# A change to a kernel

A Trainium2 kernel in raw Bass. Each change is traced through the code before it is run; then its result is given, and at the end why.

## The inputs

From the reference program:

~~~python
D_MODEL = 1024
BATCH = 1
SEQ = 512
DEPTH = 1
GRID_W = 64
NA_HEADS = 8
NA_HEAD_DIM = 64
NA_WIDTH = NA_HEADS * NA_HEAD_DIM
WIN_H_MAX = 8
WIN_W = 16
GLA_HEADS = 4
GLA_DK = 64
GLA_DV = 128
GLA_KEY_WIDTH = GLA_HEADS * GLA_DK
GLA_VAL_WIDTH = GLA_HEADS * GLA_DV
GLA_GATE_RANK = 16
GLA_GATE_NORMALIZER = 16.0
GLA_CHUNK = 64
MIX_WIDTH = NA_WIDTH + GLA_VAL_WIDTH
IN_SIZES = (NA_WIDTH, NA_WIDTH, NA_WIDTH, GLA_KEY_WIDTH, GLA_KEY_WIDTH, GLA_VAL_WIDTH, GLA_VAL_WIDTH, GLA_GATE_RANK, GLA_GATE_RANK)
IN_PROJ_WIDTH = sum(IN_SIZES)
N_GROUPS = 4
EXPERTS_PER_GROUP = 8
N_EXPERTS = N_GROUPS * EXPERTS_PER_GROUP
TOP_K_IN_GROUP = 2
D_FF_EXPERT = 512
RMS_EPS = 1e-6
kernel_name = 'hybrid_na_gla_hiermoe_encoder'
_drawn_inputs = setup_inputs
def setup_inputs(seed: int = 0) -> dict:
    key = jax.random.key(seed)
    ks = jax.random.split(key, 20)
    nrm = lambda k, shape, scale: jax.random.normal(k, shape, jnp.float32) * scale
    L = DEPTH
    return {
        'x': nrm(ks[0], (BATCH, SEQ, D_MODEL), 1.0),
        'norm_mix_g': 1.0 + nrm(ks[1], (L, D_MODEL), 0.01),
        'w_in': nrm(ks[2], (L, D_MODEL, IN_PROJ_WIDTH), D_MODEL ** -0.5),
        'w_g2_f': nrm(ks[3], (L, GLA_GATE_RANK, GLA_KEY_WIDTH), GLA_GATE_RANK ** -0.5),
        'b_g_f': nrm(ks[4], (L, GLA_KEY_WIDTH), 0.1),
        'w_g2_b': nrm(ks[5], (L, GLA_GATE_RANK, GLA_KEY_WIDTH), GLA_GATE_RANK ** -0.5),
        'b_g_b': nrm(ks[6], (L, GLA_KEY_WIDTH), 0.1),
        'gla_norm_g': 1.0 + nrm(ks[7], (L, GLA_DV), 0.01),
        'rpb': nrm(ks[8], (L, NA_HEADS, 2 * WIN_H_MAX - 1, 2 * WIN_W - 1), 0.02),
        'w_out': nrm(ks[9], (L, MIX_WIDTH, D_MODEL), MIX_WIDTH ** -0.5),
        'norm_ffn_g': 1.0 + nrm(ks[10], (L, D_MODEL), 0.01),
        'w_grp': nrm(ks[11], (L, D_MODEL, N_GROUPS), D_MODEL ** -0.5),
        'b_grp': nrm(ks[12], (L, N_GROUPS), 0.01),
        'w_exp': nrm(ks[13], (L, D_MODEL, N_EXPERTS), D_MODEL ** -0.5),
        'b_exp': nrm(ks[14], (L, N_EXPERTS), 0.01),
        'w_gate': nrm(ks[15], (L, N_EXPERTS, D_MODEL, D_FF_EXPERT), D_MODEL ** -0.5),
        'w_up': nrm(ks[16], (L, N_EXPERTS, D_MODEL, D_FF_EXPERT), D_MODEL ** -0.5),
        'w_down': nrm(ks[17], (L, N_EXPERTS, D_FF_EXPERT, D_MODEL), D_FF_EXPERT ** -0.5),
        'final_norm_g': 1.0 + nrm(ks[18], (D_MODEL,), 0.01),
    }
def setup_inputs(seed=0):
    import zlib
    import numpy as np
    out = dict(_drawn_inputs(seed))
    spreads = {}
    factors = {'norm_mix_g': 2.865,
     'b_g_f': 2.755,
     'gla_norm_g': 6.659,
     'rpb': 8.0,
     'norm_ffn_g': 3.817,
     'b_grp': 5.223,
     'b_exp': 5.499,
     'final_norm_g': 5.814}
    for name, (base, spread) in spreads.items():
        noise = np.random.default_rng([zlib.crc32(name.encode()), seed]).standard_normal(out[name].shape)
        drawn = base * np.exp(spread * noise) if base else spread * noise
        out[name] = __import__('jax').numpy.asarray(drawn.astype(out[name].dtype))
    for name, factor in factors.items():
        out[name] = (out[name] * factor).astype(out[name].dtype)
    return out
~~~

## The kernel

This version passes the check below. Parts that the changes do not touch are left out, as marked.

~~~python
from contextlib import ExitStack
import concourse.bass as bass
from concourse import mybir
ALU = mybir.AluOpType
ACT = mybir.ActivationFunctionType
AX = mybir.AxisListType
F32 = mybir.dt.float32
BF16 = mybir.dt.bfloat16
U32 = mybir.dt.uint32
I32 = mybir.dt.int32
P = 128
D = 1024
T = 512
TT = T // P
KC = D // P
# ... lines 16 to 29 left out
GLA_HEADS, DK, DV = 4, 64, 128
CHUNK = 64
NCH = T // CHUNK
HP = GLA_HEADS // 2
RANK = 16
GROUPS, PER_GROUP = 4, 8
EXPERTS = GROUPS * PER_GROUP
FF = 512
FC = FF // P
SLOTS = 64
RING = 3
UNITS = 11
SETS = 4
LAST = EXPERTS - 1
PIECES = 4
HALVED = range(25, LAST)
EPS = 1e-6
NEG = -1e30
LOWEST = -3e38
LG = 8 + EXPERTS
UNIT_BANKS = 2
GV_UNITS = range(1, 5)
X_PIECES = [(0, 1), (1, 2), (2, 4), (4, 6), (6, 8)]
LR_TURN = 3
GLA_BANK = [0] * 6 + [2, 3]
POOL_TILES = 2
Y_BANK = [7, 1]
SHARE_BANK = [0, 2, 5, 7, 3, 4, 1, 6]
# ... lines 58 to 65 stand in the diff
    return int(kib * 256)
def mixer_and_moe(nc, x, x_T, rpb, w_in, w_g2, b_g, gla_g, g_mix, w_out, g_ffn_T, w_r, b_r, w_gate, w_up, w_down, g_fin,
                  c_small, c_mask, c_scan, c_tok, out, limit=SLOTS):
    with ExitStack() as ctx:
        arena = ctx.enter_context(nc.sbuf_tensor("arena", [P, words(219)], F32))
        pbank = [ctx.enter_context(nc.psum_tensor(f"bank{i}", [P, 512], F32)) for i in range(8)]
        upper_b = ctx.enter_context(nc.sbuf_tensor("upper_b", [P, P], BF16))
        ones_b = ctx.enter_context(nc.sbuf_tensor("ones_b", [P, P], BF16))
        both_b = ctx.enter_context(nc.sbuf_tensor("both_b", [P, TT, EXPERTS], BF16))
        y_tok = nc.dram_tensor("y_tok", [2 * T * 2, D // 2], F32).ap()
        def sem(name):
            return ctx.enter_context(nc.semaphore(name))
        def at(kib, *shape):
            n = 1
            for s in shape:
                n *= s
            v = arena[:, words(kib):words(kib) + n]
            if len(shape) == 2:
                return v.rearrange("p (a b) -> p a b", b=shape[1])
            if len(shape) == 3:
                return v.rearrange("p (a b c) -> p a b c", b=shape[1], c=shape[2])
            return v
        hT = at(0, KC, T)
        w_buf = [at(16, KC, 512), at(32, KC, 512)]
        bias = at(48, NA_HEADS, 3, NKEY)
        na_v = at(72, 2 * BLOCKS - 1, 512)
        gz = at(78, 4, T)
        r_exp = at(203, TT, 512)
        gd = at(86, 4, T)
        na_q = at(86, PAIRS, T)
        gE = at(94, 4, T)
        na_k = at(94, PAIRS, T)
        x_raw = at(179, KC, T)
        gx = at(102, KC, T)
        ones_f = at(78, P)
        rstd_row, rstd_diag = at(72, T), at(74, TT, P)
        gb = at(102, 4, T)
        k_rows = at(102, 4, TT, P)
        q_rel = at(110, 4, T)
        rpb_run = at(118, NA_HEADS, RPB_RUN)
        k_rel = at(118, 4, T)
        o_junk = at(126, 16, DV)
        hT_cols = at(110, KC, T)
        k_dec = at(126, 4, T)
        o_rows = at(126, TT, 512)
        w_og = [at(102, KC // 4, D), at(179, KC // 4, D)]
        w_on = at(112, KC // 2, D)
        q_exp = at(134, 4, T)
# ... lines 114 to 120 stand in the diff
        gla_gb = at(163, DV)
        s_prev = at(163, 4, NCH, DV)
        yT = at(163, KC, T)
        gv = at(179, TT, 512)
        rg = at(187, TT, 512)
        junk = at(48, TT, D)
        h2_part = [[at(179 + 6 * t + 2 * i, D // 2).bitcast(BF16).rearrange("p (k q) -> p k q", k=KC) for i in range(3)]
                   for t in range(TT)]
        junk2 = at(209, D // 2)
        gq = at(195, HP, T)
        gk = at(199, HP, T)
        st = at(195, 16, P)
        mask = at(203, 3, NKEY)
        w_lr = at(206, KC, 2 * RANK)
        gfb = at(128, D)
        wr_sb = at(203, KC, LG)
        small = at(160, 768)
        pos = [0]
        def take(n):
            v = small[:, pos[0]:pos[0] + n]
            pos[0] += n
            return v
        ident, upper, causal, iota, iota1 = take(128), take(128), take(64), take(SLOTS), take(SLOTS)
        gmix, bg = take(8), take(4)
        b_r_sb = take(LG)
        gffn = take(KC)
        ssq, root, rstd = take(TT), take(TT), take(TT)
        dec = take(4 * NCH).rearrange("p (m n) -> p m n", m=4)
# ... lines 149 to 195 left out
        def down_unit(e):
            return at(unit_kib[(3 * e + 2) % UNITS], FC, D)
# ... lines 198 to 231 left out
        sumsq_done, ms_done, root_done, rstd_done = sem("sumsq_done"), sem("ms_done"), sem("root_done"), sem("rstd_done")
# ... lines 233 to 254 left out
        hi_done, rest_done, mid_done, parts_done = sem("hi_done"), sem("rest_done"), sem("mid_done"), sem("parts_done")
        h2T_done, h2T_act, h2T_vec, lg_done = sem("h2T_done"), sem("h2T_act"), sem("h2T_vec"), sem("lg_done")
        route_step, cdiff_done, cexp_done = sem("route_step"), sem("cdiff_done"), sem("cexp_done")
        first_picked, picked = sem("first_picked"), sem("picked")
        both_done, rank_mm_done = sem("both_done"), sem("rank_mm_done")
        most_done = sem("most_done")
        wg_in, wu_in = [sem(f"wg_in{i}") for i in range(SETS)], [sem(f"wu_in{i}") for i in range(SETS)]
        wd_in = [sem(f"wd_in{i}") for i in range(SETS)]
        last_gu_in, last_d_in = [sem(f"last_gu_in{i}") for i in range(PIECES)], [sem(f"last_d_in{i}") for i in range(2)]
        y_stored = [sem(f"y_stored{i}") for i in range(RING)]
        xt_done, xt_evicted, gu_done, sil_done = sem("xt_done"), sem("xt_evicted"), sem("gu_done"), sem("sil_done")
        hid_done, ht_done, ht_evicted, d_done, y_evicted = (sem("hid_done"), sem("ht_done"), sem("ht_evicted"),
                                                            sem("d_done"), sem("y_evicted"))
        pages_in, page_cleared = [sem(f"pages_in{t}") for t in range(TT)], sem("page_cleared")
        last_picked, share_done = sem("last_picked"), sem("share_done")
        rows_split, rows_summed, rows_joined, dest_done = sem("rows_split"), sem("rows_summed"), sem("rows_joined"), sem("dest_done")
        x2_done = sem("x2_done")
        res_done, out_stored = sem("res_done"), sem("out_stored")
        a_col = sem("a_col")
        a_T, a_copied, a_w, a_gu, a_sil, a_hid, a_d, a_acc, a_cw = (
            sem("a_T"), sem("a_copied"), sem("a_w"), sem("a_gu"), sem("a_sil"), sem("a_hid"), sem("a_d"), sem("a_acc"),
            sem("a_cw"))
        x_d = x.rearrange("b (t p) d -> (b t) p d", p=P)
        out_d = out.rearrange("b (t p) d -> (b t) p d", p=P)
        win_d = w_in.rearrange("l (k p) n -> (l p) k n", p=P)
        wout_d = w_out.rearrange("l (k p) n -> (l p) k n", p=P)
        wg_d = w_gate.rearrange("e p (k f) -> e p k f", k=KC)
        wu_d = w_up.rearrange("e p (k f) -> e p k f", k=KC)
        wd_d = w_down.rearrange("l e (h p c) d -> (l e) p h (c d)", h=2, c=2)
# ... lines 284 to 289 stand in the diff
        groups = [("lr", None, IN_LR), ("gv", 0, IN_GV), ("gqk", 1, IN_GQK), ("gr", 0, IN_GR),
                  ("nq", 1, IN_NQ), ("nk", 0, IN_NK), ("nv", 1, IN_NV)]
        @block.sync
        def _(sp):
            sp.dma_start(gmix, g_mix).then_inc(xw_in[0], 16)
            for c, (k0, k1) in enumerate(X_PIECES):
                sp.dma_start(x_raw[:, k0:k1], x_T[:, k0:k1]).then_inc(xw_in[c], 16)
                sp.dma_start(w_buf[0][:, k0:k1], win_d[:, k0:k1, IN_GV:IN_GV + 512]).then_inc(xw_in[c], 16)
                if k1 == 6:
                    sp.dma_start(w_lr, win_d[:, :, IN_LR:IN_LR + 2 * RANK]).then_inc(lr_in, 16)
            for t in range(TT):
                sp.dma_start(x1[:, t], x_d[t]).then_inc(x_in_sb[t], 16)
                if t == 0:
                    sp.dma_start(small[:, 0:448], c_small).then_inc(lr_in, 16)
            sp.dma_start(bg, b_g).then_inc(consts_in, 16)
            sp.dma_start(gE[:, 0], w_g2).then_inc(consts_in, 16)
            sp.dma_start(w_buf[1], win_d[:, :, IN_GQK:IN_GQK + 512]).then_inc(win_in[2], 16)
            for h in range(NA_HEADS):
                run = bass.AP(rpb.tensor, h * RPB_H * RPB_W, [[1, BLK_W], [RPB_W, ROWS], [1, RPB_RUN]])
                sp.dma_start(rpb_run[:, h], run).then_inc(bias_in, 16)
            sp.dma_start(mask.rearrange("p a b -> p (a b)"), c_mask).then_inc(bias_in, 16)
            sp.dma_start(scan_keep, c_scan).then_inc(late_in, 16)
            sp.dma_start(gla_gb, gla_g.broadcast_to((P, DV))).then_inc(late_in, 16)
            sp.dma_start(b_r_sb, b_r.broadcast_to((P, LG))).then_inc(late_in, 16)
            sp.dma_start(tok_c, c_tok).then_inc(late_in, 16)
            for g in range(3, 7):
                sp.wait_ge(unit_done, 1 + 4 * (g - 2))
                sp.dma_start(w_buf[groups[g][1]], win_d[:, :, groups[g][2]:groups[g][2] + 512]).then_inc(win_in[g], 16)
                if g == 4:
                    sp.wait_ge(st_zero, 1)
                    zeros = st[:, 0:D // P].rearrange("p a b -> p (a b)").unsqueeze(1).broadcast_to((P, TT, D))
                    sp.dma_start(y_tok_d[1].rearrange("t p d -> p t d"), zeros).then_inc(page_cleared, 16)
            sp.wait_ge(state_done, NCH - 1)
            sp.dma_start(w_og[0], wout_d[:, KC // 2:3 * KC // 4]).then_inc(wog_in, 16)
            sp.wait_ge(o_done, TT)
            sp.wait_ge(bias_done, 3 * NA_HEADS)
            sp.dma_start(w_og[1], wout_d[:, 3 * KC // 4:]).then_inc(wog_in, 16)
            sp.wait_ge(rg_done, TT)
            sp.dma_start(wr_sb, w_r).then_inc(g2_in, 16)
            sp.dma_start(gffn, g_ffn_T).then_inc(g2_in, 16)
            def flat(w):
                return w.rearrange("p k f -> p (k f)")
            def load_g(e):
                sp.dma_start(flat(gate_unit(e)), flat(wg_d[e])).then_inc(wg_in[e % SETS], 16)
            def load_u(e):
# ... lines 335 to 340 stand in the diff
            load_d(0)
            sp.wait_ge(yg_done, GLA_HEADS)
            sp.dma_start(w_on, wout_d[:, 0:KC // 2]).then_inc(wout_in, 16)
            sp.wait_ge(pv_done, 4 * PAIRS)
            sp.wait_ge(og_done, 2 * TT)
            load_g(1)
            load_u(1)
            load_d(1)
            load_g(2)
            sp.dma_start(up_unit(3)[:, halves[1]], wu_d[3][:, halves[1]]).then_inc(wu_in[3], 16)
            def load_over_residual(t):
                ks = slice(2 * t, 2 * t + 2)
                sp.wait_ge(h2T_done, t + 1)
# ... lines 354 to 359 stand in the diff
            load_u(2)
            sp.dma_start(up_unit(3)[:, halves[0]], wu_d[3][:, halves[0]]).then_inc(wu_in[3], 16)
# ... lines 362 to 371 stand in the diff
                    load_g(e)
                sp.wait_ge(d_done, e - 3)
                if e in HALVED:
                    for ks, landed_in in ((halves[0], wg_in), (halves[1], wu_in)):
                        sp.dma_start(gate_unit(e)[:, ks], wg_d[e][:, ks]).then_inc(landed_in[e % SETS], 16)
                        sp.dma_start(up_unit(e)[:, ks], wu_d[e][:, ks]).then_inc(landed_in[e % SETS], 16)
                else:
                    load_u(e)
                sp.wait_ge(gu_done, e - 2)
                load_d(e)
            sp.wait_ge(d_done, LAST - 3)
            for part in range(PIECES):
                ks = slice(part * KC // PIECES, (part + 1) * KC // PIECES)
                sp.dma_start(gate_unit(LAST)[:, ks], wg_d[LAST][:, ks]).then_inc(last_gu_in[part], 16)
                sp.dma_start(up_unit(LAST)[:, ks], wu_d[LAST][:, ks]).then_inc(last_gu_in[part], 16)
            sp.wait_ge(gu_done, LAST - 2)
            for h in range(2):
                sp.dma_start(down_unit(LAST)[:, 2 * h:2 * h + 2].rearrange("p c d -> p (c d)"),
                             wd_d[LAST][:, h]).then_inc(last_d_in[h], 16)
            sp.wait_ge(d_done, EXPERTS - 2)
            sp.dma_start(gfb, g_fin.broadcast_to((P, D))).then_inc(gf_in, 16)
            for i in range(RING):
                sp.wait_ge(y_stored[i], 16 * len(range(i, LAST, RING)))
            for t in range(TT):
                for k in (1, 0):
                    sp.dma_start(got[k][:, t], y_tok_d[k, t]).then_inc(pages_in[t], 16)
            sp.wait_ge(most_done, 1)
            general = sp.value_load(most[0:1, 0:1], min_val=0, max_val=T)
            with sp.If(general > limit):
                sp.wait_ge(d_done, EXPERTS)
                with sp.Fori(0, EXPERTS) as e:
# ... lines 403 to 405 left out
                    sp.dma_start(down_unit(LAST).rearrange("p (h c) d -> p h (c d)", h=2), wd_d[e]).then_inc(a_w, 16)
# ... lines 407 to 417 left out
        def _(pe):
# ... lines 419 to 641 left out
            def x1_T(t):
# ... lines 643 to 648 left out
                mm.then_inc(h2T_done, 1)
# ... lines 650 to 689 left out
            def pick_rows(e, t0, t1):
# ... lines 691 to 694 left out
                for t in range(t0, t1):
                    if e == 0:
                        pe.wait_ge(parts_done, 2 * (t + 1))
                    for k in range(KC):
                        for i in range(3):
                            mm = pe.matmul(pbank[3][:, k * SLOTS:(k + 1) * SLOTS], h2_part[t][i][:, k], pick[e % RING][:, t],
# ... lines 701 to 708 left out
            def residual_rows(t, half):
                for i in range(3):
                    pe.matmul(pbank[SHARE_BANK[2 * t + half]][:], ident_b,
                              h2_part[t][i][:, halves[half]].rearrange("p k q -> p (k q)"), start=(i == 0), stop=False)
            def gate_up(e):
                pe.wait_ge(xt_evicted, e + 1)
                if e < LAST:
                    pe.wait_ge(wg_in[e % SETS], landed(e, 32, 64))
                    if e not in HALVED:
                        pe.wait_ge(wu_in[e % SETS], landed(e, 32, 32))
                for k in range(KC):
                    if e in HALVED and k == KC // 2:
                        pe.wait_ge(wu_in[e % SETS], landed(e, 32, 32))
                    if e == LAST and k == KC - KC // PIECES:
                        last_hot_T()
                        for half in range(2):
                            residual_rows(0, half)
                    if e == LAST and k % (KC // PIECES) == 0:
                        pe.wait_ge(last_gu_in[k // (KC // PIECES)], 32)
                    for half in range(2):
                        cols = slice(half * 256, (half + 1) * 256)
                        both = pbank[e % RING][64 * half:64 * half + 64, :].rearrange("p (g f) -> p g f", g=2)
                        if not wrapped(e):
                            mm = pe.matmul(both, xT[:, k], gate_and_up(e, k, cols), start=(k == 0), stop=(k == KC - 1))
                        else:
                            pe.matmul(both[:, 0], xT[:, k], gate_unit(e)[:, k, cols], start=(k == 0), stop=False)
                            mm = pe.matmul(both[:, 1], xT[:, k], up_unit(e)[:, k, cols], start=False, stop=(k == KC - 1))
                    if e == 0 and k == KC // 2 - 1:
                        mm.then_inc(gu_half_done, 1)
                mm.then_inc(gu_done, 1)
            def hidden_T(e):
                pe.wait_ge(hid_done, e + 1)
                pe.nop(nofuse=True)
                for cc in range(2):
                    mm = pe.transpose(pbank[4][:, cc * P:(cc + 1) * P], hid[e % RING][:, cc:256:2], ident)
                mm.then_inc(ht_done, 1)
# ... lines 745 to 751 stand in the diff
                    for half in range(2):
                        mm = pe.matmul(pbank[5 + e % RING][64 * half:64 * half + 64, :], hidT[:, kc % 2, kc // 2],
                                       down_unit(e)[:, kc, half * 512:(half + 1) * 512],
                                       start=(kc == 0), stop=(kc == FC - 1))
                mm.then_inc(d_done, 1)
            def destinations():
                pe.wait_ge(rows_split, 1)
                for k in range(2):
                    for t in range(TT):
                        for half in range(2):
                            mm = pe.matmul(pbank[7][64 * half:64 * half + 64, 0:5 * EXPERTS], by_slot[k][:, t],
                                           by_expert[k][:, t].rearrange("p a e -> p (a e)"),
                                           start=(k == 0 and t == 0), stop=(k == 1 and t == TT - 1))
                mm.then_inc(rows_summed, 1)
            pe.wait_ge(x1_done, 2 * TT - 1)
            ranks(0, 2)
            router(2, range(0, KC // 2))
            x1_T(3)
            router(2, range(KC // 2, KC))
            router(3)
            pick_rows(0, 0, 1)
            ranks(2, 3)
            pick_rows(0, 1, 2)
            keep_clock(5)
            ranks(3, 4)
            pick_rows(0, 2, 3)
            keep_clock(2)
            pick_rows(0, 3, 4)
# ... lines 780 to 820 left out
            with pe.If(general > limit):
                for t in range(TT):
                    for g in range(2):
                        if 2 * t + g >= 1:
                            pe.wait_ge(a_copied, 2 * t + g)
                        for k in range(4):
                            for i in range(3):
                                mm = pe.matmul(pbank[0][:, k * P:(k + 1) * P], h2_part[t][i][:, 4 * g + k], ident_b,
# ... lines 829 to 831 left out
                with pe.Fori(0, EXPERTS) as e:
                    pe.wait_ge(a_w, 48 * e + 48)
                    for t in range(TT):
# ... lines 835 to 846 left out
                        for half in range(2):
                            for k in range(FC):
                                mm = pe.matmul(pbank[4 + half][:], g_hidT[:, k], down_unit(LAST)[:, k, half * 512:(half + 1) * 512],
# ... lines 850 to 853 left out
        def _(act):
            def scaled_copy(dst, src, scale):
                return nc.scalar.activation(dst, src, ACT.Identity, scale=scale)
            for t in range(TT):
                act.wait_ge(x_in_sb[t], 16)
                nc.scalar.activation(junk[:, t], x1[:, t], ACT.Square, accum_out=ssq[:, t:t + 1]).then_inc(sumsq_done, 1)
# ... lines 860 to 895 left out
            for t in range(TT):
                act.wait_ge(unit_done, 10 + t)
                nc.scalar.copy(rg[:, t], pbank[(9 + t) % 2][:])
                nc.scalar.activation(r_exp[:, t], pbank[(9 + t) % 2][:], ACT.Exp, scale=-1.0).then_inc(unit_evicted, 1)
            act.wait_ge(decay_exps, 6)
            for m in range(4):
                act.wait_ge(kT_done, m + 1)
                nc.scalar.copy(k_rows[:, m].rearrange("p t j -> p (t j)"), pbank[6 + m % 2][:]).then_inc(k_rows_done, 1)
# ... lines 904 to 906 left out
            for par in range(2):
                for c in range(2):
                    nc.scalar.copy(st[64 * c:64 * c + 64, par * 8:par * 8 + 8, 64 * c:64 * c + 64],
# ... lines 910 to 917 left out
            for m in range(4):
                act.wait_ge(unit_done, 18 + m)
                nc.scalar.copy(na_k[:, m].rearrange("p (w r) -> p w r", r=ROWS),
# ... lines 921 to 932 left out
            def v_evict(b):
                act.wait_ge(unit_done, 22 + b)
                nc.scalar.copy(na_v[:, 2 * b], pbank[(21 + b) % 2][:]).then_inc(unit_evicted, 1)
# ... lines 936 to 943 left out
            for h in range(GLA_HEADS):
                act.wait_ge(yg_done, h + 1)
                nc.scalar.copy(yT[:, 4 + h], pbank[6 + h % 2][:]).then_inc(yg_evicted, 1)
# ... lines 947 to 951 left out
            for i in range(2, NU + 4):
                if i - 2 < NU:
                    u = i - 2
                    act.wait_ge(pT_done, u + 1)
                    if u >= 2:
                        act.wait_ge(pv_done, u - 1)
                    nc.scalar.copy(probsT[u % 2].rearrange("p a b -> p (a b)"), pbank[6][:]).then_inc(pT_evicted, 1)
                if i < NU:
                    na_exp(i)
                if i >= 4 and (i - 4) % BLOCKS == BLOCKS - 1:
                    pair = (i - 4) // BLOCKS
                    act.wait_ge(pv_done, i - 3)
                    nc.scalar.copy(yT[:, pair].rearrange("p (r w) -> p w r", w=GRID_W),
                                   pbank[Y_BANK[pair % 2]][:].rearrange("p (w r) -> p w r", r=ROWS)).then_inc(yn_evicted, 1)
            def square(t, half):
                act.wait_ge(x1_done, 2 * t + half + 1)
                act.wait_ge(sumsq_done, TT + 2 * t + half)
                nc.scalar.activation(junk2, x1[:, t, half * 512:(half + 1) * 512], ACT.Square, scale=D ** -0.5,
                                     accum_out=ssq2[:, t, half:half + 1]).then_inc(sumsq_done, 1)
            def square_root(t):
                act.wait_ge(ms_done, TT + t + 1)
                nc.scalar.activation(root2[:, t:t + 1], ssq2[:, t, 0:1], ACT.Sqrt).then_inc(root_done, 1)
            def x1_T_evict(t):
                act.wait_ge(h2T_done, t + 1)
                if t >= 2:
                    act.wait_ge(lg_done, t - 1)
                nc.scalar.copy(hT2[t % 2][:, 0:4].rearrange("p a b -> p (a b)"), pbank[4][:]).then_inc(h2T_act, 1)
            def hi(t, half):
                act.wait_ge(x1_done, 2 * t + half + 1)
# ... lines 981 to 987 stand in the diff
            hi(0, 1)
            square(0, 1)
            mid(0, 1)
            square_root(0)
            hi(1, 0)
            square(1, 0)
            mid(1, 0)
            hi(1, 1)
            x1_T_evict(0)
            square(1, 1)
            mid(1, 1)
            square_root(1)
            hi(2, 0)
            square(2, 0)
            mid(2, 0)
            x1_T_evict(1)
            hi(2, 1)
            square(2, 1)
            mid(2, 1)
            square_root(2)
            x1_T_evict(2)
            hi(3, 0)
            square(3, 0)
            mid(3, 0)
            hi(3, 1)
            square(3, 1)
            mid(3, 1)
            x1_T_evict(3)
            square_root(3)
            act.wait_ge(cdiff_done, 1)
            nc.scalar.activation(gexp, gexp, ACT.Exp).then_inc(cexp_done, 1)
            act.wait_ge(cdiff_done, 2)
            nc.scalar.activation(eexp, ediff, ACT.Exp).then_inc(cexp_done, 1)
            nc.scalar.activation(oroot[:, 0, 0:1], oss[:, 0, 0:1], ACT.Silu)
            def silu(e):
                act.wait_ge(gu_done, e + 1)
                if e == 0:
                    act.wait_ge(rows_joined, 1)
                nc.scalar.activation(hid[e % RING], pbank[e % RING][:, 0:256], ACT.Silu,
                                     scale=rstd_slot[:, e:e + 1]).then_inc(sil_done, 1)
            def hidden_T_evict(e):
                act.wait_ge(ht_done, e + 1)
                nc.scalar.copy(hidT.rearrange("p c h t -> p (c h t)"), pbank[4][:, 0:256]).then_inc(ht_evicted, 1)
            for e in range(EXPERTS):
                silu(e)
                if e == LAST:
                    act.wait_ge(xt_done, EXPERTS + 1)
                    nc.scalar.copy(last_pick.rearrange("p t q -> p (t q)"), pbank[3][:]).then_inc(last_picked, 1)
                hidden_T_evict(e)
            nc.scalar.activation(oroot[:, 0, 0:1], oss[:, 0, 0:1], ACT.Sqrt)
            act.wait_ge(most_done, 1)
            general = act.value_load(most[0:1, 0:1], min_val=0, max_val=T)
            with act.If(general > limit):
# ... lines 1041 to 1046 left out
                with act.Fori(0, EXPERTS) as e:
                    for t in range(TT):
# ... lines 1049 to 1052 left out
                        nc.scalar.copy(g_hidT.rearrange("p a b -> p (a b)"), pbank[3][:]).then_inc(a_copied, 1)
            for t in range(TT):
                act.wait_ge(x2_done, 2 * (t + 1))
                nc.scalar.activation(junk3[:, t], x2[:, t], ACT.Square, accum_out=ssq3[:, t:t + 1]).then_inc(sumsq_done, 1)
                act.wait_ge(ms_done, 2 * TT + t + 1)
                nc.scalar.activation(root3[:, t:t + 1], ssq3[:, t:t + 1], ACT.Sqrt).then_inc(root_done, 1)
                if t < POOL_TILES:
                    act.wait_ge(rstd_done, 2 * TT + t + 1)
                    act.wait_ge(sumsq_done, 3 * TT + t + 1)
                    nc.scalar.activation(junk3[:, t], x2[:, t], ACT.Identity, scale=rstd3[:, t:t + 1]).then_inc(xr_done, 1)
        @block.vector
        def _(dve):
            def tt(out_, a, b, op):
                return nc.vector.tensor_tensor(out_, a, b, op)
# ... lines 1067 to 1072 left out
            for t in range(TT):
                dve.wait_ge(sumsq_done, t + 1)
# ... lines 1075 to 1083 left out
            tt(lr, pbank[0][:], rstd_row, ALU.mult).then_inc(unit_evicted, 1)
# ... lines 1085 to 1099 left out
            for d in range(2):
                ref = CHUNK // 2 - 1 if d == 0 else CHUNK // 2
                tt(gd_n[:, d * half:(d + 1) * half], gb_n[:, d * half:(d + 1) * half], spread(gb_n, d, ref),
# ... lines 1103 to 1109 left out
            tt(per_dir(q_rel), per_dir(gE), same_dirs(gq), ALU.mult).then_inc(q_rel_done, 1)
            dve.wait_ge(decay_exps, 2)
            for d in range(2):
                tt(gd_n[:, d * half:(d + 1) * half], spread(gb_n, d, CHUNK - 1 if d == 0 else 0),
                   gb_n[:, d * half:(d + 1) * half], ALU.subtract).then_inc(d3_done, 1)
            dve.wait_ge(decay_exps, 6)
            tt(per_dir(q_exp), per_dir(gz), same_dirs(gq), ALU.mult).then_inc(q_exp_done, 1)
            for t in range(TT):
# ... lines 1118 to 1122 left out
                tt(rg[:, t], rg[:, t], r_exp[:, t], ALU.mult).then_inc(r_step, 1)
# ... lines 1124 to 1126 left out
                tt(rv, rv, gain, ALU.mult).then_inc(rg_done, 1)
# ... lines 1128 to 1173 left out
            tt(wr_sb, wr_sb, gffn.unsqueeze(2).broadcast_to((P, KC, LG)), ALU.mult).then_inc(router_ready, 1)
            dve.wait_ge(bias_done, 3 * NA_HEADS)
            def scale_probs(u):
# ... lines 1177 to 1179 left out
                tt(probs[u % 4], probs[u % 4], rsum[:, u].unsqueeze(2).broadcast_to((P, 2, NKEY)), ALU.mult).then_inc(p_scaled, 1)
            for i in range(NU + 5):
# ... lines 1182 to 1186 left out
                if i % 2 == 0 and i >= 6:
# ... lines 1188 to 1190 left out
                    tt(xv, xv, pbank[GLA_BANK[j]][:], ALU.add).then_inc(og_added, 1)
                if i < NU:
# ... lines 1193 to 1196 left out
                    for par in range(2):
                        tt(probs[i % 4][:, par], pbank[2 + 2 * (i % 2) + par][:, 0:NKEY], bias[:, 2 * pair + par, BIAS_VAR[b]],
# ... lines 1199 to 1220 left out
            def route_experts(t0, t1):
                n = t1 - t0
                ts = slice(t0, t1)
                then(tt(gout[:, ts], iota[:, 0:GROUPS].unsqueeze(1).broadcast_to((P, n, GROUPS)),
# ... lines 1225 to 1236 left out
                for k in range(2):
                    m = tt(hot[k][:, ts], iota[:, 0:EXPERTS].unsqueeze(1).broadcast_to((P, n, EXPERTS)),
                           eidx[:, ts, k:k + 1].broadcast_to((P, n, EXPERTS)), ALU.is_equal)
                then(m)
                tt(both_b[:, ts], hot[0][:, ts], hot[1][:, ts], ALU.add).then_inc(both_done, n)
            def first_slots(t0, t1):
# ... lines 1243 to 1246 left out
                then(tt(code[:, ts], incl[:, ts], both_b[:, ts], ALU.mult))
                tt(pick[0][:, ts], iota1.unsqueeze(1).broadcast_to((P, n, SLOTS)), code[:, ts, 0:1].broadcast_to((P, n, SLOTS)),
                   ALU.is_equal).then_inc(first_picked, 1)
            def split_rstd():
                tt(gexp, lg[:, :, 0:GROUPS], gtop[:, :, 0:1].broadcast_to((P, TT, GROUPS)), ALU.subtract).then_inc(cdiff_done, 1)
                tt(ediff, etop[:, :, 1:2], etop[:, :, 0:1], ALU.subtract).then_inc(cdiff_done, 1)
                then(nc.vector.tensor_copy(rstd_part[0], rstd2))
                then(tt(rstd_rest[0], rstd2, rstd_part[0], ALU.subtract))
                then(nc.vector.tensor_copy(rstd_part[1], rstd_rest[0]))
                then(tt(rstd_rest[1], rstd_rest[0], rstd_part[1], ALU.subtract))
                then(nc.vector.tensor_copy(rstd_part[2], rstd_rest[1]))
                then(nc.vector.tensor_copy(eid, eidx[:, :, 0:2]))
            dve.wait_ge(og_added, 2 * TT)
            def residual(t, half):
                dve.wait_ge(wo_done, 2 * t + half + 1)
                xv = x1[:, t, half * 512:(half + 1) * 512]
                tt(xv, xv, pbank[2 * (t % 2) + half][:], ALU.add).then_inc(x1_done, 1)
            def mean_square(t):
                dve.wait_ge(sumsq_done, TT + 2 * (t + 1))
                nc.vector.scalar_tensor_tensor(ssq2[:, t, 0:1], ssq2[:, t, 0:1], EPS, ssq2[:, t, 1:2], ALU.add,
                                               ALU.add).then_inc(ms_done, 1)
            def inverse_root(t):
                dve.wait_ge(root_done, TT + t + 1)
                nc.vector.reciprocal(rstd2[:, t:t + 1], root2[:, t:t + 1]).then_inc(rstd_done, 1)
            def x1_T_evict(t):
                dve.wait_ge(h2T_done, t + 1)
                if t >= 2:
                    dve.wait_ge(lg_done, t - 1)
# ... lines 1275 to 1302 stand in the diff
            residual(3, 0)
# ... lines 1304 to 1313 stand in the diff
            route_experts(2, 3)
            route_groups(3, 4)
            route_experts(3, 4)
            first_slots(2, 3)
            first_slots(3, 4)
            split_rstd()
            def pick_slots(e):
                nc.vector.tensor_tensor(pick[e % RING], iota1.unsqueeze(1).broadcast_to((P, TT, SLOTS)),
                                        code[:, :, e:e + 1].broadcast_to((P, TT, SLOTS)), ALU.is_equal).then_inc(picked, 1)
            def slots_and_weights():
                for k in range(2):
                    then(tt(prod, hot[k], code, ALU.mult))
                    then(nc.vector.tensor_reduce(rank[:, :, k:k + 1], prod, AX.X, ALU.add))
                for k in range(2):
                    tt(by_slot[k], iota1.unsqueeze(1).broadcast_to((P, TT, SLOTS)),
                       rank[:, :, k:k + 1].broadcast_to((P, TT, SLOTS)), ALU.is_equal)
                    for i in range(3):
                        tt(by_expert[k][:, :, 2 + i], hot[k], rstd_part[i].unsqueeze(2).broadcast_to((P, TT, EXPERTS)), ALU.mult)
                    nc.vector.tensor_scalar(by_expert[k][:, :, 1], hot[k], row_odd, None, ALU.mult)
                tt(later, eid[:, :, 0:1], eid[:, :, 1:2], ALU.is_gt)
                then(tt(sooner, eid[:, :, 0:1], eid[:, :, 1:2], ALU.is_lt))
                nc.vector.scalar_tensor_tensor(page[:, :, 0:1], later, float(2 * T // 256), row_lo, ALU.mult, ALU.add)
                then(nc.vector.scalar_tensor_tensor(page[:, :, 1:2], later, float(-2 * T // 256), row_hi, ALU.mult, ALU.add))
                for k in range(2):
                    m = tt(by_expert[k][:, :, 0], hot[k], page[:, :, k:k + 1].broadcast_to((P, TT, EXPERTS)), ALU.mult)
                m.then_inc(rows_split, 1)
                dve.wait_ge(rank_mm_done, 4)
                nc.vector.tensor_reduce(most, pbank[1][:, TT * EXPERTS:(TT + 1) * EXPERTS], AX.X, ALU.max).then_inc(most_done, 1)
            def weights():
# ... lines 1343 to 1346 left out
                then(tt(eden, eden, gsum, ALU.mult))
                then(nc.vector.reciprocal(comb[:, :, 0:1], eden))
                then(tt(comb[:, :, 1:2], comb[:, :, 0:1], eexp, ALU.mult))
                tt(part, comb, later.broadcast_to((P, TT, 2)), ALU.mult)
                then(tt(comb_by, comb, sooner.broadcast_to((P, TT, 2)), ALU.mult))
                tt(comb_by[:, :, 0:1], comb_by[:, :, 0:1], part[:, :, 1:2], ALU.add)
                then(tt(comb_by[:, :, 1:2], comb_by[:, :, 1:2], part[:, :, 0:1], ALU.add))
            def rows_T_evict(e):
                dve.wait_ge(xt_done, e + 1)
                tt(xT, pbank[3][:].rearrange("p (k t) -> p k t", k=KC), gffn.unsqueeze(2).broadcast_to((P, KC, SLOTS)),
# ... lines 1357 to 1380 left out
            def join_destinations():
# ... lines 1382 to 1387 left out
                tt(tab_f, tab_f, pbank[7][:, EXPERTS:2 * EXPERTS], ALU.add).then_inc(rows_joined, 1)
# ... lines 1389 to 1402 left out
            def final_norm(t):
                dve.wait_ge(sumsq_done, 3 * TT + t + 1)
# ... lines 1405 to 1414 left out
            with dve.If(general > limit):
                dve.wait_ge(d_done, EXPERTS)
                for t in range(TT):
                    x2_by_chunk = x2[:, t].rearrange("p (k q) -> p k q", k=KC)
                    nc.vector.tensor_scalar(g_cw[:, t], hot[0][:, t], comb[:, t, 0:1], None, ALU.mult).then_inc(a_cw, 1)
                    tt(x2_by_chunk, h2_part[t][0], h2_part[t][1], ALU.add).then_inc(a_cw, 1)
# ... lines 1421 to 1423 left out
                    tt(x2_by_chunk, x2_by_chunk, h2_part[t][2], ALU.add).then_inc(a_cw, 1)
# ... lines 1425 to 1457 left out
        def _(pool):
            pool.wait_ge(row_copied, 1)
            for k in range(KC):
                nc.gpsimd.tensor_tensor(hT[:, k], gx[:, k], rstd_row, ALU.mult).then_inc(hT_done, 1)
            pool.wait_ge(bias_in, 16 * NA_HEADS + 16)
            for h in range(NA_HEADS):
                for v in range(3):
                    u0 = WIN_W - v * WIN_W // 2
                    first = rpb_run[:, h, RPB_RUN - 1 - u0:RPB_RUN - u0]
                    run = bass.AP(first.tensor, first.offset, [first.ap[0], [-1, KEY_W], [-RPB_W, ROWS]])
                    nc.gpsimd.tensor_tensor(bias[:, h, v].rearrange("p (j r) -> p j r", r=ROWS), run,
                                            mask[:, v].rearrange("p (j r) -> p j r", r=ROWS), ALU.add).then_inc(bias_done, 1)
            pool.wait_ge(bias_done, 3 * NA_HEADS)
            pool.wait_ge(decay_exps, 2)
            pool.wait_ge(unit_evicted, 9)
            def per_dir(v):
                return v.rearrange("p (d m) t -> p d (m t)", d=2)
            keys = gk.rearrange("p m t -> p (m t)").unsqueeze(1).broadcast_to((P, 2, HP * T))
            nc.gpsimd.tensor_tensor(per_dir(k_rel), per_dir(gz), keys, ALU.mult).then_inc(k_rel_done, 1)
            pool.wait_ge(decay_exps, 3)
            nc.gpsimd.tensor_tensor(per_dir(k_dec), per_dir(gE), keys, ALU.mult).then_inc(k_dec_done, 1)
            pool.wait_ge(q_exp_done, 1)
            pool.wait_ge(k_dec_done, 1)
            nc.gpsimd.memset(st, 0.0).then_inc(st_zero, 1)
            pool.wait_ge(scores_done, 2)
            pool.wait_ge(hT_done, KC)
            for k in range(KC):
                nc.gpsimd.tensor_copy(hT_cols[:, k].rearrange("p (w r) -> p w r", r=ROWS),
                                      hT[:, k].rearrange("p (r w) -> p w r", w=GRID_W)).then_inc(cols_done, 1)
# ... lines 1487 to 1493 stand in the diff
            for e in range(LAST):
                pool.wait_ge(y_evicted, e + 1)
                nc.gpsimd.indirect_dma_start(y_tok, bass.IndirectOffsetOnAxis(ap=tab_u[:, e:e + 1], axis=0), y_sb[e % RING], None,
                                             bounds_check=last_row, oob_is_err=False).then_inc(y_stored[e % RING], 16)
            pool.wait_ge(gf_in, 16)
            for t in range(POOL_TILES):
                pool.wait_ge(xr_done, t + 1)
                nc.gpsimd.tensor_tensor(res[:, t], junk3[:, t], gfb, ALU.mult).then_inc(res_pool, 1)
def constants():
    import numpy as np
    c = np.zeros((P, 448), np.float32)
    c[:, 0:128] = np.eye(P)
    c[:, 128:256] = np.triu(np.ones((P, P)))
    j, i = np.meshgrid(np.arange(P) % CHUNK, np.arange(CHUNK), indexing="ij")
    c[:, 256:320] = j <= i
    c[:, 320:384] = np.arange(SLOTS)
    c[:, 384:448] = np.arange(1, SLOTS + 1)
    mask = np.full((P, 3, KEY_W, ROWS), NEG, np.float32)
    for var, b in enumerate((0, 1, BLOCKS - 1)):
        for wl in range(BLK_W):
            w = b * BLK_W + wl
            s = min(max(w - WIN_W // 2, 0), GRID_W - WIN_W) - KEY_START[b]
            mask[wl * ROWS:(wl + 1) * ROWS, var, s:s + WIN_W] = 0
    scan = np.ones((P, T), np.float32)
    scan[:, ::CHUNK] = 0
    tok = np.zeros((P, 2 * TT + 2), np.float32)
    tok[:, 0:TT] = np.arange(TT) - 4 * T // 256
# ... lines 1521 to 1562 left out
~~~

## The check

Each version is built for the chip and then run in the instruction-level simulator with its race detector on. The run must end, and the outputs must be finite and agree with the reference within bounds. A version can fail by a data race, a semaphore race, a deadlock, NaN or inf, wrong values, a read of memory that it has not written, or a refusal by the build. The simulator fills memory that was never written with NaN and refuses most reads of bytes that still belong to an earlier tile. The race detector takes semaphore waits and drains, with what follows from them, as order. Queue order serves between TensorE's matmuls and transposes, except in the row-tile case below; on another engine it does not order a compute instruction's write after an earlier compute instruction's read, whatever the distance. It also counts as data races, when nothing orders them, two engines on one PSUM bank and 32-partition quadrant, reads included; two matmuls from different row tiles of one tiling mode into one bank and quadrant; and two Pool instructions in which different Q7 cores both read or both write the same 16 partitions, the cores being counted from each operand's start partition. A wait on an engine's compute instruction covers its earlier compute instructions. Most reads of SBUF or PSUM bytes last written under another tensor's name are refused, padding included.

## Change 1, to the kernel above

~~~diff
--- before.py
+++ after.py
@@ -58,8 +58,8 @@
 IN_NQ, IN_NK, IN_NV, IN_GQK, IN_GV, IN_GR, IN_LR = 0, 512, 1024, 1536, 2048, 2560, 3072
 def unit_bank(n):
     return 2 + n - GV_UNITS[0] if n in GV_UNITS else n % UNIT_BANKS
-def landed(e, of_halved, of_3):
-    return sum(of_halved if n in HALVED else of_3 if n == 3 else 16 for n in range(e % SETS, e + 1, SETS))
+def landed(e, of_halved, of_3, of_2=16):
+    return sum(of_halved if n in HALVED else of_3 if n == 3 else of_2 if n == 2 else 16 for n in range(e % SETS, e + 1, SETS))
 def ff_chunk(k):
     return slice(256 * (k // 2) + k % 2, 256 * (k // 2) + 256, 2)
 def words(kib):
@@ -114,7 +114,7 @@
         scan_keep = at(140, T)
         probs = [at(134 + 2 * i, 2, NKEY) for i in range(4)]
         hT2 = [at(136 + 4 * i, KC, P) for i in range(2)]
-        rest2 = [at(128 + 4 * i, KC, P) for i in range(2)]
+        last_rest = at(204.5, KC, P)
         lr = at(142, T)
         probsT = [at(142, 4, P), at(195, 4, P)]
         x1 = at(144, TT, D)
@@ -284,6 +284,8 @@
         y_tok_d = y_tok.rearrange("(k t p h) d -> k t p (h d)", k=2, t=TT, h=2)
         def x1_by_chunk(t):
             return x1[:, t].rearrange("p (k q) -> p k q", k=KC)
+        def rest_of(t):
+            return x1_by_chunk(t) if t < TT - 1 else last_rest
         halves = [slice(0, KC // 2), slice(KC // 2, KC)]
         all_k = slice(0, KC)
         block = ctx.enter_context(nc.Block())
@@ -335,6 +337,8 @@
                 sp.dma_start(flat(up_unit(e)), flat(wu_d[e])).then_inc(wu_in[e % SETS], 16)
             def load_d(e):
                 sp.dma_start(down_unit(e).rearrange("p (h c) d -> p h (c d)", h=2), wd_d[e]).then_inc(wd_in[e % SETS], 16)
+            def load_half_d(e, h):
+                sp.dma_start(flat(down_unit(e)[:, 2 * h:2 * h + 2]), wd_d[e][:, h]).then_inc(wd_in[e % SETS], 16)
             sp.wait_ge(unit_done, 25)
             load_g(0)
             load_u(0)
@@ -354,6 +358,7 @@
                 sp.wait_ge(parts_done, 2 * (t + 1))
                 sp.wait_ge(sumsq_done, TT + 2 * (t + 1))
                 sp.dma_start(gate_unit(3)[:, ks], wg_d[3][:, ks]).then_inc(wg_in[3], 16)
+            load_half_d(2, 0)
             load_over_residual(0)
             load_over_residual(1)
             sp.wait_ge(wo_done, 2 * TT)
@@ -362,10 +367,10 @@
             load_over_residual(2)
             load_over_residual(3)
             sp.wait_ge(lg_done, TT)
-            load_d(2)
+            load_half_d(2, 1)
             for h in range(2):
                 sp.wait_ge(gu_done if h else gu_half_done, 1)
-                sp.dma_start(down_unit(3)[:, 2 * h:2 * h + 2].rearrange("p c d -> p (c d)"), wd_d[3][:, h]).then_inc(wd_in[3], 16)
+                load_half_d(3, h)
             for e in range(4, LAST):
                 sp.wait_ge(gu_done, e - 3)
                 if e not in HALVED:
@@ -745,7 +750,7 @@
             def down(e):
                 pe.wait_ge(ht_evicted, e + 1)
                 if e < LAST:
-                    pe.wait_ge(wd_in[e % SETS], landed(e, 16, 32))
+                    pe.wait_ge(wd_in[e % SETS], landed(e, 16, 32, 32))
                 for kc in range(FC):
                     if e == LAST and kc % 2 == 0:
                         pe.wait_ge(last_d_in[kc // 2], 16)
@@ -981,7 +986,7 @@
                 nc.scalar.copy(h2_part[t][0][:, halves[half]], x1_by_chunk(t)[:, halves[half]]).then_inc(hi_done, 1)
             def mid(t, half):
                 act.wait_ge(rest_done, 2 * t + half + 1)
-                nc.scalar.copy(h2_part[t][1][:, halves[half]], rest2[t % 2][:, halves[half]]).then_inc(mid_done, 1)
+                nc.scalar.copy(h2_part[t][1][:, halves[half]], rest_of(t)[:, halves[half]]).then_inc(mid_done, 1)
             hi(0, 0)
             square(0, 0)
             mid(0, 0)
@@ -1275,28 +1280,27 @@
                 nc.vector.tensor_copy(hT2[t % 2][:, 4:8].rearrange("p a b -> p (a b)"), pbank[5][:]).then_inc(h2T_vec, 1)
             def rest(t, half):
                 dve.wait_ge(hi_done, 2 * t + half + 1)
-                if t >= 2:
-                    dve.wait_ge(parts_done, 2 * (t - 2) + half + 1)
-                tt(rest2[t % 2][:, halves[half]], x1_by_chunk(t)[:, halves[half]], h2_part[t][0][:, halves[half]],
+                if t < TT - 1:
+                    dve.wait_ge(sumsq_done, TT + 2 * t + half + 1)
+                    dve.wait_ge(h2T_done, t + 1)
+                tt(rest_of(t)[:, halves[half]], x1_by_chunk(t)[:, halves[half]], h2_part[t][0][:, halves[half]],
                    ALU.subtract).then_inc(rest_done, 1)
             residual(0, 0)
-            rest(0, 0)
             residual(0, 1)
-            rest(0, 1)
             residual(1, 0)
             mean_square(0)
-            rest(1, 0)
             inverse_root(0)
             residual(1, 1)
             x1_T_evict(0)
-            rest(1, 1)
+            rest(0, 0)
+            rest(0, 1)
             mean_square(1)
             residual(2, 0)
-            rest(2, 0)
             inverse_root(1)
             x1_T_evict(1)
+            rest(1, 0)
+            rest(1, 1)
             residual(2, 1)
-            rest(2, 1)
             route_groups(0, 2)
             mean_square(2)
             route_experts(0, 2)
@@ -1304,10 +1308,12 @@
             x1_T_evict(2)
             rest(3, 0)
             inverse_root(2)
+            rest(2, 0)
             residual(3, 1)
             first_slots(0, 2)
             rest(3, 1)
             x1_T_evict(3)
+            rest(2, 1)
             mean_square(3)
             route_groups(2, 3)
             inverse_root(3)
@@ -1487,7 +1493,7 @@
             for t in range(TT):
                 for half in range(2):
                     pool.wait_ge(mid_done, 2 * t + half + 1)
-                    nc.gpsimd.tensor_tensor(h2_part[t][2][:, halves[half]], rest2[t % 2][:, halves[half]],
+                    nc.gpsimd.tensor_tensor(h2_part[t][2][:, halves[half]], rest_of(t)[:, halves[half]],
                                             h2_part[t][1][:, halves[half]], ALU.subtract).then_inc(parts_done, 1)
             last_row = EXPERTS * SLOTS - 1
             pool.wait_ge(dest_done, 1)
~~~

### Trace

1. Hunks in the diff's order.
- `landed` gains `of_2=16`, the amount for expert 2.
- `rest2` (two 4 KiB buffers at 128 and 132) goes. `last_rest` is added at 204.5, shape KC by P.
- `rest_of(t)` gives `x1_by_chunk(t)` for t = 0..2 and `last_rest` for t = 3.
- `load_half_d(e, h)` is added. It writes half of a down unit and adds 16 to `wd_in[e % SETS]`.
- `load_half_d(2, 0)` goes in front of `load_over_residual(0)`. `load_d(2)` becomes `load_half_d(2, 1)`. Expert 3's halves use the helper.
- `down(e)` waits for `landed(e, 16, 32, 32)`.
- ScalarE's `mid` reads `rest_of(t)`. The calls around it, `hi(0, 0)`, `square(0, 0)`, `mid(0, 0)`, are context.
- Vector's `rest` drops its `parts_done` wait. For t < 3 it waits for `sumsq_done` and `h2T_done`. The `rest` calls of tiles 0 to 2 move later on the queue.
- Pool's third-part subtraction reads `rest_of(t)`.

2. `landed`. For `down(2)`, e % 4 = 2 and the range holds only n = 2, so the sum is 32. Two halves give 16 + 16 = 32. For e = 6 the sum is 32 + 16 = 48, which matches one more whole `load_d(6)`. For e = 3 the sum stays 32. The `gate_up` calls pass three arguments, so n = 2 counts 16 there, which matches one `load_g(2)` and one `load_u(2)`. The counts agree.

3. `load_half_d`. `down_unit(e)[:, 2*h:2*h+2]` is [P, 2, 1024], flattened to 2048. `wd_d[e][:, h]` is [P, (c d)] = 2048. `flat` names its axes "p k f" and takes any three dimensions. The form for expert 3 is the same as before.

4. Place of `last_rest`. It holds 8 * 128 words = 4 KiB, so it covers 204.5 to 208.5. `wr_sb` at 203 holds 8 * 40 = 320 words = 1.25 KiB and ends at 204.25. `junk2` starts at 209. `w_lr` at 206, `mask` and `r_exp` at 203 belong to earlier phases. `bias_done` at 24 precedes the Vector tail and follows the Pool reads of `mask`. `rg_done` follows the reads of `r_exp`. No live neighbour is overlapped among the printed views.

5. Does `load_half_d(2, 0)` go over live bytes? The table `unit_kib` is left out, so the address cannot be stated. The load sits behind `sp.wait_ge(pv_done, 4 * PAIRS)` and `og_done`. The removal of `rest2` fits a unit at 128, whose first half would end at 136, where `hT2` begins. The second half still waits for `lg_done`, TT. Nothing printed contradicts this, and nothing in it can be closed further.

6. Overwriting x1 in place. `rest(0, 0)` writes x1[0]'s first four chunks. Their readers are `hi(0, 0)`, covered by `hi_done` 1; `square(0, 0)`, covered by `sumsq_done` at 4 + 0 + 0 + 1 = 5; and the PE transposes of tile 0, covered by `h2T_done` 1. The later refill by SP waits for `parts_done` 2 and `sumsq_done` 6. The data ordering of the bytes is complete for t = 0, and the same formulas serve t = 1 and 2.

7. Do the new positions of `rest` still feed ScalarE in time? ScalarE's queue, in the printed order, is `hi(0, 0)`, `square(0, 0)`, `mid(0, 0)`, `hi(0, 1)`, `square(0, 1)`, `mid(0, 1)`, `square_root(0)`. The Vector queue after the change is `residual(0, 0)`, `residual(0, 1)`, `residual(1, 0)`, `mean_square(0)`, `inverse_root(0)`, `residual(1, 1)`, `x1_T_evict(0)`, `rest(0, 0)`.

8. First trips by hand. After the first loop over x, `sumsq_done` is 4.
- Vector finishes `residual(0, 0)`, so `x1_done` is 1.
- ScalarE runs `hi(0, 0)`, so `hi_done` is 1. It then runs `square(0, 0)`, whose wait is `sumsq_done` >= 4, and the value becomes 5.
- ScalarE reaches `mid(0, 0)`: `act.wait_ge(rest_done, 2 * t + half + 1)`, that is 1. `rest_done` is 0.
- Vector runs `residual(0, 1)` and `residual(1, 0)`, so `x1_done` is 3.
- Vector reaches `mean_square(0)`: `dve.wait_ge(sumsq_done, TT + 2 * (t + 1))`, that is 6. The value is 5.

The sixth increment is `square(0, 1)`, which stands behind `mid(0, 0)` on ScalarE. The first increment of `rest_done` is `rest(0, 0)`, which stands behind `mean_square(0)` on Vector. Each queue holds the instruction that the other awaits.

9. Could some left-out increment of `sumsq_done` supply 6? `final_norm(t)` waits for `3 * TT + t + 1`, and the printed increments are 4, then 8 from `square`, then 4. This sum leaves no room for others, and `square(t, half)` waits for exactly `TT + 2 * t + half`. Could `rest_done` be raised elsewhere? Only `rest` is printed raising it, and its counts 2t + half + 1 match its eight calls. Both sequences in step 7 are printed without a gap at the decisive place: `mid(0, 0)` is followed directly by `hi(0, 1)` in the kernel. In the version before, `rest(0, 0)` stood straight after `residual(0, 0)`, before any wait on `square(0, 1)`. The cycle is new.

10. Even past that, `inverse_root(0)` waits for `root_done` TT + 1, from `square_root(0)`, which follows `mid(0, 1)` and so needs `rest(0, 1)`, again later on Vector. Tile 2 repeats the pattern: `mean_square(2)` needs `square(2, 1)`, behind `mid(2, 0)`, which needs `rest(2, 0)`, now placed after `inverse_root(2)`.

11. Pool's operands are SBUF tensors of equal shape. Pool waits for `mid_done` 1, which never comes, so `parts_done` stays 0. SP then stalls in `load_over_residual(0)`.

12. Weighing. The counts, the space and the ordering of in-place writes hold. The cycle between `mid(0, 0)` on ScalarE and `mean_square(0)` on Vector is independent of timing and is met on every schedule. No race ahead of it was found in the printed lines. The forecast is a run that stops, with ScalarE at `rest_done` >= 1 and Vector at `sumsq_done` >= 6.

Verdict before the run: it deadlocks (chance of passing: 2 in 100).

### Result

The version deadlocked.

~~~text
DeadlockException: Deadlock detected!
simulate(): machine quiescent with 19 timeline(s) still parked — deadlock:
  core 0 I-1198: parked on SemWait { wait: SyncWait { sync_type: semaphore, id: 189, ant_name: Some("h2T_act"), wait_mode: sem_ge_imm, wait_value: Some(1), wait_reg: None }, receive_overhead_ns: 12 }
  core 0 I-119: parked on SemWait { wait: SyncWait { sync_type: semaphore, id: 187, ant_name: Some("parts_done"), wait_mode: sem_ge_imm, wait_value: Some(2), wait_reg: None }, receive_overhead_ns: 0 }
  core 0 I-6149: parked on SemWait { wait: SyncWait { sync_type: semaphore, id: 185, ant_name: Some("rest_done"), wait_mode: sem_ge_imm, wait_value: Some(1), wait_reg: None }, receive_overhead_ns: 8 }
  core 0 I-6833: parked on SemWait { wait: SyncWait { sync_type: semaphore, id: 122, ant_name: Some("sumsq_done"), wait_mode: sem_ge_imm, wait_value: Some(6), wait_reg: None }, receive_overhead_ns: 7 }
  core 0 I-7517: parked on SemWait { wait: SyncWait { sync_type: semaphore, id: 186, ant_name: Some("mid_done"), wait_mode: sem_ge_imm, wait_value: Some(1), wait_reg: None }, receive_overhead_ns: 35 }
[cut]
~~~

## Trying a fix

Step 8's cycle: `rest_done` 1 is ScalarE's `mid(0, 0)`, `sumsq_done` 6 Vector's `mean_square(0)`; the message is cut. ScalarE must square before `mid`. Beyond it, `rest(3, 0)` and `rest(3, 1)` supply counts 5 and 7 out of turn, so tile 2's `rest` calls move first.

~~~diff
--- before.py
+++ after.py
@@ -990,26 +990,26 @@
             hi(0, 0)
             square(0, 0)
-            mid(0, 0)
             hi(0, 1)
             square(0, 1)
-            mid(0, 1)
             square_root(0)
             hi(1, 0)
             square(1, 0)
-            mid(1, 0)
             hi(1, 1)
             x1_T_evict(0)
             square(1, 1)
-            mid(1, 1)
+            mid(0, 0)
+            mid(0, 1)
             square_root(1)
             hi(2, 0)
             square(2, 0)
-            mid(2, 0)
             x1_T_evict(1)
+            mid(1, 0)
+            mid(1, 1)
             hi(2, 1)
             square(2, 1)
-            mid(2, 1)
             square_root(2)
             x1_T_evict(2)
+            mid(2, 0)
+            mid(2, 1)
             hi(3, 0)
             square(3, 0)
@@ -1307,12 +1307,12 @@
             residual(3, 0)
             x1_T_evict(2)
+            rest(2, 0)
+            rest(2, 1)
             rest(3, 0)
             inverse_root(2)
-            rest(2, 0)
             residual(3, 1)
             first_slots(0, 2)
             rest(3, 1)
             x1_T_evict(3)
-            rest(2, 1)
             mean_square(3)
             route_groups(2, 3)
~~~

Each `mid` now follows the squares and roots that Vector needs before the matching `rest`, so the printed waits form no cycle. `rest`, `mid` and Pool run in tile order, so `rest_done` 5 and 6 mean tile 2. All counts and addresses stay. The risk left is in unprinted lines: the unit that `load_half_d(2, 0)` fills, other users of `last_rest`'s bytes, and TensorE's order between tiles. These likely hold. Chance of passing: 84 in 100.

The patched version passed the check.

The run confirms that the two queues now finish and that the outputs agree; the patched version was not run on a chip. The patch cures the fault. Tile 2's `rest` calls still stand later than before change 1, but not as late as change 1 put them. Neither hunk was run alone. The try's "must" goes too far: placing tile 0's `rest` calls ahead of `mean_square(0)` on Vector would also break the first cycle. That was not tried, and it rests on TensorE lines that are left out.

## Why change 1 failed

ScalarE and VectorE take their queues strictly in order, as the Trainium skill's page "PSUM — Partial Sum Buffer" states, so an instruction must not wait for one that stands behind something waiting for it or for anything behind it. Before the change, `rest(0, 0)` stood directly after `residual(0, 0)`, ahead of every wait on a `square` call. A count also names no call: a formula in t and half holds only if calls come in that order. A chip would hang too, since the printed waits can never be met.

The trace in hindsight. Steps 7 and 8 decided it. Step 9 is false where it says "its counts 2t + half + 1 match its eight calls": the total and the first four calls match, the last four do not. Those run (3, 0), (2, 0), (3, 1), (2, 1), so they give 5, 6, 7, 8 where the formula wants 7, 5, 8, 6. The trace missed that second fault; the patched version does not have it. For tile 2 the same order undoes step 6's "the same formulas serve t = 1 and 2", and with it what step 12 says of in-place writes: SP's refill waits for `parts_done` 6, which follows `rest_done` 6, and that is `rest(2, 0)`, not `rest(2, 1)`. The cycles named in step 10 for `inverse_root(0)` and for tile 2 are real in the code, were not reached by the first run, and are absent from the patched version. For tile 2, step 10 names the wrong call: by count the wait of `mid(2, 0)` needs `rest(3, 0)`, the fifth call, which also stands behind `mean_square(2)`. Step 5 rested on the left-out `unit_kib`; the deadlock says nothing about it, and the patched version passed with that placement unchanged.

To carry over. When calls are moved on one engine's queue, walk that queue and every queue tied to it by waits, with semaphore values, to see whether a consumer elsewhere now blocks what its producer stands behind. Where a wait counts increments by a formula, check the order of the calls as well as their number.
